# A change to a kernel

A Trainium2 kernel in raw Bass. Each change is traced through the code before it is run; then its result is given, and at the end why.

## The inputs

From the reference program:

~~~python
D_MODEL = 1024
BATCH = 1
SEQ = 1024
DEPTH = 1
GRID_W = 64
CTX_LEN = 256
HEAD_DIM = 64
A_HEADS = 8
A_KV_HEADS = 2
A_WINDOW = 128
A_BLOCK = 128
B_HEADS = 8
NA_MAX_KH = 8
NA_KW = 16
NA_ROW_BLOCK = 2
A_WIDTH = A_HEADS * HEAD_DIM
A_KV_WIDTH = A_KV_HEADS * HEAD_DIM
B_WIDTH = B_HEADS * HEAD_DIM
MIX_WIDTH = A_WIDTH + B_WIDTH
IN_COLS = A_WIDTH + 2 * A_KV_WIDTH + 3 * B_WIDTH
FFN_HIDDEN = -(-8 * D_MODEL // (3 * 256)) * 256
N_MOD = 6
ROPE_BASE = 10000.0
EPS = 1e-6
CHUNK = 64
D_MIX = D_MODEL
D_A = D_MIX // 2
D_B = D_MIX - D_A
A_HEADS_2 = 4
A_HEAD_DIM = D_A // A_HEADS_2
B_HEADS_2 = 4
B_DK = D_B // 2
B_DV = D_B
B_HEAD_K = B_DK // B_HEADS_2
B_HEAD_V = B_DV // B_HEADS_2
B_GATE_RANK = 16
B_GATE_TAU = 16.0
D_FF = 4 * D_MODEL
D_IN = 2 * D_A + 2 * B_DK + 2 * B_DV + B_GATE_RANK
_drawn_inputs = setup_inputs
def setup_inputs(seed=0):
    out = dict(first_inputs(seed))
    for name, value in second_inputs(seed + 1).items():
        if name != "x":
            out[name + "_2"] = value
    return out
def setup_inputs(seed=0):
    import zlib
    import numpy as np
    out = dict(_drawn_inputs(seed))
    spreads = {}
    factors = {'norm1_g': 4.218,
     'qn_a': 8.0,
     'kn_a': 8.0,
     'sink_a': 8.0,
     'qn_b': 8.0,
     'kn_b': 8.0,
     'rpb_b': 8.0,
     'on_a': 3.521,
     'on_b': 3.519,
     'norm2_g': 2.826,
     'gmlp_ln_g_2': 19.262,
     'gmlp_ln_b_2': 45.446,
     'gla_out_g_2': 10.122,
     'gmlp_bs_2': 8.0,
     'gmlp_out_g_2': 6.361,
     'post_mix_g_2': 2.957,
     'pre_ff_g_2': 2.773,
     'post_ff_g_2': 3.1}
    for name, (base, spread) in spreads.items():
        noise = np.random.default_rng([zlib.crc32(name.encode()), seed]).standard_normal(out[name].shape)
        drawn = base * np.exp(spread * noise) if base else spread * noise
        out[name] = __import__('jax').numpy.asarray(drawn.astype(out[name].dtype))
    for name, factor in factors.items():
        out[name] = (out[name] * factor).astype(out[name].dtype)
    return out
~~~

## The kernel

This version passes the check below. Parts that the changes do not touch are left out, as marked.

~~~python
from contextlib import ExitStack
import numpy as np
import concourse.bass as bass
from concourse import mybir
F32 = mybir.dt.float32
F32R = mybir.dt.float32r
ALU = mybir.AluOpType
ACT = mybir.ActivationFunctionType
AX_X = mybir.AxisListType.X
ds = bass.ds
P = 128
D = 1024
S = 1024
CTX = 256
NT = S // P
NC = CTX // P
KT = D // P
HD = 64
A_KV = 128
AW = 512
KVW = A_KV + AW
GRID = 64
PN = 256
# ... lines 24 to 26 left out
EPS = 1e-6
# ... lines 28 to 35 left out
def bcast(ap, axis, n):
    shape = list(ap.shape)
    return ap.unsqueeze(axis).broadcast_to(shape[:axis] + [n] + shape[axis:])
def program(nc, t, out):
# ... lines 40 to 53 left out
    ident = fixed("ident", [P])
# ... lines 55 to 62 left out
    neg_half = fixed("neg_half", [40])
# ... lines 64 to 68 left out
    hsum = fixed("hsum", [10, 4])
    hms = fixed("hms", [10, 4])
    hrs = fixed("hrs", [10, 4])
# ... lines 72 to 89 left out
    hsq = fixed("hsq", [2, PN])
# ... lines 91 to 96 left out
    k_nat = at("k_nat", [10, KVW], F32, k_off)
    v_nat = at("v_nat", [10, KVW], F32, v_off)
    xn_pair = [xn, at("xn_2", [2, D], F32, k_off)]
    vec_rows = at("vec_rows", [P], F32, k_off + 8192)
    vec_cols = at("vec_cols", [24], F32, k_off + 8704)
    mod_cols = at("mod_cols", [2, 16], F32, k_off + 8832)
    gain_cols = at("gain_cols", [2, KT], F32, k_off + 8960)
# ... lines 104 to 127 left out
    rpb_pad = nc.dram_tensor("rpb_pad", [RPAD + 8 * RPH + RPAD], F32, kind="Internal").ap()
    RPL = RPAD + 8 * RPH + RPAD
    rpb_skew = nc.dram_tensor("rpb_skew", [GRID * (RPL + 1)], F32, kind="Internal").ap()
    mod_dram = nc.dram_tensor("mod_dram", [4, D], F32, kind="Internal").ap()
    ctx = ExitStack()
    with ctx:
        ps = ctx.enter_context(nc.psum_tensor("ps", [P, 8, 512], F32))
        def sem(name):
            return ctx.enter_context(nc.semaphore(name))
        early_sems = []
        def early(name):
            early_sems.append(nc.alloc_semaphore(name=name))
# ... lines 140 to 146 stand in the diff
        cond_in, pe_consts_in = early("cond_in"), early("pe_consts_in")
        banks_clear = early("banks_clear")
        ready = sem("ready")
        cond_done = early("cond_done")
        part_done, part_evac, mod_done = early("part_done"), early("part_evac"), early("mod_done")
        w_landed, w_landed_2, w_hi_done, w_lo_done = sem("w_landed"), sem("w_landed_2"), sem("w_hi_done"), sem("w_lo_done")
        ss_done, ms_done, rs_done = sem("ss_done"), sem("ms_done"), sem("rs_done")
        xn_done, tr_done, th_done, tl_done = sem("xn_done"), sem("tr_done"), sem("th_done"), sem("tl_done")
        dense_done, dense_evac = sem("dense_done"), sem("dense_evac")
        hsum_done, hms_done, hrs_done = early("hsum_done"), early("hms_done"), early("hrs_done")
        modb_in, neg_done = early("modb_in"), early("neg_done")
        hn_done, hg_done, roped = early("hn_done"), early("hg_done"), early("roped")
        skewed, pad_done, bias_in = early("skewed"), early("pad_done"), early("bias_in")
# ... lines 160 to 181 left out
        def load_weights(sp, p, source, dst=None):
            if isinstance(p, int) and p in SECOND:
                if p > 1:
                    sp.wait_ge(w_lo_done, p - 1)
                sp.dma_start(stage_2[:, :].rearrange("p (k n) -> p k n", k=KT), source).then_inc(w_landed_2, 16)
# ... lines 187 to 191 left out
            sp.dma_start(stage_up() if dst is None else dst, source).then_inc(w_landed, 16)
# ... lines 193 to 221 left out
        def norm_tile(pool, j, before, width, groups=1):
# ... lines 223 to 226 left out
            pool.tensor_scalar(msq[:, cols], sumsq[:, cols], 1.0 / width, EPS, ALU.mult, ALU.add).then_inc(ms_done, 1)
# ... lines 228 to 230 left out
            pool.tensor_tensor(rstd[:, cols], msq[:, cols], neg_half[:, cols], ALU.pow).then_inc(rs_done, 1)
        def sum_tile(act, j, before, source):
# ... lines 233 to 236 left out
            act.activation(junk[:, :], source, ACT.Square, accum_out=sumsq[:, j:j + 1]).then_inc(ss_done, 1)
        def scale_tile(dve, j, b, before, source, gain):
            dve.wait_ge(rs_done, before + j + 1)
            if before:
                dve.wait_ge(tr_done, before + j - 1)
            dve.scalar_tensor_tensor(out=xn[:, b, :], in0=source, scalar=rstd[:, j:j + 1] if isinstance(j, int) else rstd[:, ds(j, 1)],
                                     in1=gain, op0=ALU.mult, op1=ALU.mult).then_inc(xn_done, 1)
# ... lines 244 to 246 left out
        def turned(b, bank0=4, step=2):
            return ps[:, bank0 + step * b:bank0 + step * b + 2, :].rearrange("p a (k n) -> p (a k) n", n=P)
        def turn_tile(pe, j, b, before, bank0=4, step=2):
            pe.wait_ge(xn_done, before + j + 1)
            if before:
                pe.wait_ge(tl_done, before + j - 1)
            for k in range(KT):
                mm = pe.transpose(ps[:, bank0 + step * b + k // 4, (k % 4) * P:(k % 4 + 1) * P],
                                  xn[:, b, k * P:(k + 1) * P], ident[:, :])
            mm.then_inc(tr_done, 1)
        def tile_cols(x, j):
            return x[:, :, j * P:(j + 1) * P] if isinstance(j, int) else x[:, :, ds(j * P, P)]
        def turned_hi(act, j, b, before, bank0=4, at=0, step=2):
            act.wait_ge(tr_done, before + 1)
            act.wait_ge(tr_done, before + j + 1)
            act.activation(tile_cols(ht_hi, j + at), turned(b, bank0, step), ACT.Copy).then_inc(th_done, 1)
        def turned_lo(dve, j, b, before, bank0=4, at=0, step=2):
            dve.wait_ge(th_done, before + j + 1)
            dve.tensor_tensor(tile_cols(ht_lo, j + at), turned(b, bank0, step), tile_cols(ht_hi, j + at).bitcast(F32), ALU.subtract).then_inc(tl_done, 1)
        def norms_pool(pool, n, before, width, groups=1):
            for j in range(n):
                norm_tile(pool, j, before, width, groups)
# ... lines 269 to 291 stand in the diff
            for b in range(2):
                dve.wait_ge(th_done, 2 * i + b + 1)
                dve.tensor_tensor(tile_cols(ht_lo, at + b), pair_rows(i, b), tile_cols(ht_hi, at + b).bitcast(F32), ALU.subtract).then_inc(tl_done, 1)
        def panel_used(p):
            if p < P_X:
                return dense_done, NC * (p + 1)
            if p < P_O:
                return dense_done, D_X + NT * (p - P_X + 1)
            return dense_done, D_O + NT * (p - P_O + 1)
        def split_hi(act, p, slot, used=None):
# ... lines 302 to 306 left out
            act.activation(w_hi[:, slot, :], staged(p)[:, :], ACT.Copy).then_inc(w_hi_done, 1)
# ... lines 308 to 310 left out
        def rows_pe(pe, p, slot, tiles, tiles_before, d0, lag=4, at=0, bank_of=None, weights=None):
# ... lines 312 to 314 left out
            for j in range(tiles):
                pe.wait_ge(tl_done, tiles_before + j + 1)
                if not isinstance(d0, int) or d0 + j >= lag:
                    pe.wait_ge(dense_evac, d0 + j + 1 - lag)
                bank = (bank_of or bank_of_row)(j)
# ... lines 320 to 324 left out
                mm.then_inc(dense_done, 1)
# ... lines 326 to 334 left out
        C_PANELS = [("k", 0, A_KV, 1, False), ("k", A_KV, PN, 3, False), ("k", A_KV + PN, PN, 3, False),
# ... lines 336 to 346 left out
        def heads_act(act, panel, p_next, tiles, t0, d0, sq0, bank0=0):
            kind, col, width, gain, _ = panel
            if p_next is not None:
                split_hi(act, p_next, p_next % 2)
            for j, b in each_tile(act, tiles):
                act.wait_ge(dense_done, d0 + 1)
                act.wait_ge(dense_done, d0 + j + 1)
                bank = ps[:, bank0 + b, 0:PN]
                if kind == "v":
                    act.activation(row_tile(v_nat, t0 + j, col, PN), bank, ACT.Copy).then_inc(dense_evac, 1)
                    continue
                if width < PN:
                    act.activation(row_tile(v_nat, t0 + j, 0, A_KV), bank[:, A_KV:PN], ACT.Copy)
                if kind == "q" and col < AW:
                    act.activation(row_tile(q_nat, t0 + j, 0, AW).rearrange("p (i j d) -> p i j d", j=2, d=HD)[:, :, col // PN, :],
                                   bank[:, 0:width].rearrange("p (i d) -> p i d", d=HD), ACT.Copy)
                else:
                    act.activation(row_tile(q_nat if kind == "q" else k_nat, t0 + j, col, width), bank[:, 0:width], ACT.Copy)
                if not (isinstance(j, int) and sq0 + j < 2):
                    act.wait_ge(hsum_done, sq0 + j - 1)
                act.activation(hsq[:, b % 2, 0:width], bank[:, 0:width], ACT.Square).then_inc(dense_evac, 1)
        def row_tile(nat, j, col, width):
            if isinstance(j, int):
                return nat[:, j, col:col + width]
            return nat[:, ds(j, 1), col:col + width].squeeze(1)
        def head_rows(panel, tiles, t0):
            kind, col, width, _, _ = panel
            if kind == "q" and col < AW:
                return q_nat[:, t0:t0 + tiles, 0:AW].rearrange("p t (i j d) -> p t i j d", j=2, d=HD)[:, :, :, col // PN, :]
            return (q_nat if kind == "q" else k_nat)[:, t0:t0 + tiles, col:col + width].rearrange("p t (h d) -> p t h d", d=HD)
# ... lines 377 to 380 left out
        def heads_dve(dve, panel, before, p_next, tiles, t0, d0, sq0, n, mods=None):
            if p_next is not None:
                split_lo(dve, p_next, p_next % 2)
            if before is not None:
                heads_scale(dve, before, tiles, t0, n - 1)
            kind, col, width, gain, _ = panel
            for j in range(tiles):
                if kind != "v":
                    dve.wait_ge(dense_evac, d0 + j + 1)
                    if j == 0 and n:
                        dve.wait_ge(hms_done, n)
                    dve.tensor_reduce(hsum[:, j, 0:width // HD],
                                      hsq[:, j % 2, 0:width].rearrange("p (h d) -> p h d", d=HD),
                                      AX_X, ALU.add).then_inc(hsum_done, 1)
                if mods is not None and j >= 4:
                    mods(j)
# ... lines 397 to 400 left out
        def pool_roots(pool, panel, tiles, n, sums):
            H = panel[2] // HD
            pool.wait_ge(hsum_done, sums)
            if n:
                pool.wait_ge(hrs_done, n)
            pool.tensor_scalar(hms[:, 0:tiles, 0:H], hsum[:, 0:tiles, 0:H], 1.0 / HD, EPS, ALU.mult, ALU.add).then_inc(hms_done, 1)
            pool.wait_ge(hms_done, n + 1)
            if n:
                pool.wait_ge(hn_done, n)
            half = neg_half[:, 0:tiles * H].rearrange("p (t h) -> p t h", h=H)
            pool.tensor_tensor(hrs[:, 0:tiles, 0:H], hms[:, 0:tiles, 0:H], half, ALU.pow).then_inc(hrs_done, 1)
        def pool_gains(pool, panel, tiles, t0, n):
            kind, col, width, gain, turn = panel
            H = width // HD
# ... lines 415 to 452 left out
        def modx_dve_part(dve, m):
            dve.wait_ge(modx_part, m + 1)
            if m == 0:
                dve.wait_ge(tl_done, T_O)
# ... lines 457 to 468 left out
        def keys_pe(pe):
            pe_turn_q(pe, 0, 0, 0)
            pe.wait_ge(dense_evac, D_O)
            pe.wait_ge(modx_row, 16)
            for j in range(10):
                if j >= 3:
                    pe.wait_ge(kt_lo, j - 2)
                for h in range(5):
                    col = A_KV + P * h if h < 4 else 0
                    mm = pe.transpose(ps[:, 2 * (j % 3) + h // 4, (h % 4) * P:(h % 4 + 1) * P], k_nat[:, j, col:col + P], ident[:, :])
                mm.then_inc(kt_tr, 1)
        def keys_act(act):
            act.wait_ge(*panel_used(P_O - 1))
            act_q(act, 0, 0, 0)
            for j in range(10):
                act.wait_ge(kt_tr, j + 1)
                act.activation(kt[:, :, 0, j * P:(j + 1) * P], turned_keys(j), ACT.Copy).then_inc(kt_hi, 1)
# ... lines 486 to 494 left out
        C_AT = NT - NC
        def pool_c(pool):
            for i in range(NT // 2):
                for j in (2 * i, 2 * i + 1):
# ... lines 499 to 508 stand in the diff
                    if b == 0 and 1 <= s < 4:
                        pair_turn(pe, s, q_nat[:, 2 * s - 2:2 * s, :])
            pair_turn(pe, 4, q_nat[:, 6:8, :])
        def act_c(act):
            def x_sums(i):
# ... lines 514 to 540 stand in the diff
            return 32 * ph + NB * i + n
        def quad(ph, i, n):
            return 8 * ph + 2 * i + n // 4
        def local(ph, n):
            if ph == A:
                first, last = max(n - 1, 0), min(n + 1, NT - 1)
                return first, P * (last - first + 1), first - (n - 1)
# ... lines 548 to 552 left out
        def chunks(ph, n):
            first, width, _ = local(ph, n)
            return [(NT, P), (NT + 1, P)] + [(first + c, min(P, width - c * P)) for c in range((width + P - 1) // P)]
        def joined(ph, n):
# ... lines 557 to 592 left out
        def pe_scores(pe, ph, i, n):
            u = unit(ph, i, n)
            first, width, _ = local(ph, n)
# ... lines 596 to 621 left out
        def pe_values(pe, ph, i, n):
# ... lines 623 to 628 left out
            for c, (tile, rows) in enumerate(every):
                for j in range(2):
                    col = HD * j if ph == A else A_KV + P * i + HD * j
# ... lines 632 to 666 left out
        def act_exp(act, ph, i, n, j):
            u = unit(ph, i, n)
            _, width, _ = local(ph, n)
# ... lines 670 to 674 left out
            act.activation(probs_s[:, j, first:8 + CTX + width], masked_s[:, j, first:8 + CTX + width], ACT.Exp, bias=low,
                           scale=-1.0, accum_out=den[:, n % 2, j, 0:1]).then_inc(exp_done, 1)
# ... lines 677 to 679 left out
        def act_p(act, ph, i, n):
# ... lines 681 to 684 left out
            cols, source = turned_p(ph, n)
# ... lines 686 to 722 left out
        def dve_min(dve, ph, i, n, j):
            u = unit(ph, i, n)
            first, width, at0 = local(ph, n)
# ... lines 726 to 733 left out
            both = ps[:, 2 * j:2 * j + 2, :].rearrange("p a n -> p (a n)")
# ... lines 735 to 754 left out
        def dve_p(dve, ph, i, n):
# ... lines 756 to 759 left out
            cols, source = turned_p(ph, n)
# ... lines 761 to 864 left out
        def out_scale(dve, j):
            dve.wait_ge(rs_done, T_O + j + 1)
            dve.wait_ge(tr_done, T_O + j - 1)
            dst, root = out_row[j % 2], [rstd[:, 2 * j + g:2 * j + g + 1] for g in range(2)]
# ... lines 869 to 904 left out
        def _(sp):
# ... lines 906 to 939 left out
        def _(pool):
            pool.memset(neg_half[:, :], -0.5).then_inc(ready, 1)
# ... lines 942 to 947 left out
        def _(pe):
# ... lines 949 to 952 left out
            pe.transpose(ps[:, 3, 0:24], vec_rows[0:24, :], ident[0:24, 0:24]).then_inc(vec_turned, 1)
            for j in range(8):
# ... lines 955 to 965 left out
                for e in range(2):
                    col = 2 * (2 * j + e)
                    pe.matmul(ps[:, 2, col:col + 2], mod_part[:, j % 2, e * P:(e + 1) * P], picks[:, :, 0], start=True, stop=True).then_inc(mod_done, 1)
            pe_c(pe)
            pe.wait_ge(dense_evac, D_X)
# ... lines 971 to 979 left out
            for _ in rows_pe(pe, P_X + 8, (P_X + 8) % 2, NT, T_X, D_X + NT * 8):
# ... lines 981 to 985 left out
        def _(act):
            act.wait_ge(cond_in, 32)
            act.activation(cond[:, :, :], cond[:, :, :], ACT.Silu).then_inc(cond_done, 1)
            act.wait_ge(ctx_landed, 16)
# ... lines 990 to 995 stand in the diff
                heads_act(act, panel, P_X + n + 1, NT, 0, D_X + NT * n, 6 + NT * n)
            for j in range(NT):
                act.wait_ge(dense_done, D_X + NT * 8 + j + 1)
                act.activation(v_nat[:, j, X_PANELS[8][1]:X_PANELS[8][1] + PN], ps[:, j % 4, 0:PN], ACT.Copy).then_inc(dense_evac, 1)
# ... lines 1000 to 1003 left out
        def _(dve):
# ... lines 1005 to 1020 left out
            dve.tensor_tensor(mod_cols[:, :, :], ps[:, 2, 0:32].rearrange("p (m w) -> p w m", w=2), bcast(vec_cols[:, 0:16], 1, 2),
                              ALU.add).then_inc(cols_done, 1)
            dve.wait_ge(cols_done, 1)
            dve.scalar_tensor_tensor(out=gain_cols[:, :, :], in0=mod_cols[:, :, KT:16], scalar=1.0, in1=bcast(vec_cols[:, 16:24], 1, 2),
                                     op0=ALU.add, op1=ALU.mult).then_inc(cols_done, 1)
            dve.wait_ge(cols_done, 2)
# ... lines 1027 to 1029 left out
            dve.wait_ge(consts_in, 16 * 8)
            for g in (0, 2):
                dve.tensor_scalar(head_gain[:, g, :], head_gain[:, g, :], -HD ** -0.5, None, ALU.mult).then_inc(neg_done, 1)
            dve.tensor_scalar(neg_sink[:, :], neg_sink[:, :], -1.0, None, ALU.mult).then_inc(neg_done, 1)
            n = 3
# ... lines 1035 to 1040 stand in the diff
                last, n = (panel, n + 1) if panel[0] != "v" else (None, n)
            keys_dve(dve)
            attention_dve(dve)
            last_dve(dve)
        done.close()
# ... lines 1046 to 1050 left out
        x1_dram = nc.dram_tensor("x1_dram", [S, D], F32, kind="Internal").ap()
        def units(base, *ns):
            return [base + 2048 * n for n in ns]
        P1, P2, P6, P5, P7, P3, P4 = range(7)
# ... lines 1055 to 1057 left out
        LOOK = 5
# ... lines 1059 to 1061 left out
        def seven(tag, n, kinds, w_up, w_down, rows_at, t_at, act_at, s_at, side_at, tiny_at, first=None):
# ... lines 1063 to 1137 left out
            def half(j, k):
# ... lines 1139 to 1157 left out
            def turn_block(pe, g, j):
# ... lines 1159 to 1165 left out
                source = (half(4 + j, 1), half(j, 0), half(4 + j, 0), half(4 + j, 1), half(j, 1))[g]
# ... lines 1167 to 1178 left out
            def block_lo(dve, g, j):
                dve.wait_ge(f.hi7, f0.hi7 + 4 + 4 * g + j + 1)
                dve.tensor_tensor(late_block(1, g, j), bank_late(4 * g + j), late_block(0, g, j).bitcast(F32), ALU.subtract).then_inc(f.lo7, 1)
            def mix_first(dve, j):
                a, c, d = half(j, 0), half(4 + j, 0), half(4 + j, 1)
                dve.wait_ge(f.turned, f0.turned + j + 1)
                dve.wait_ge(f.rows, f0.rows + 4 + j + 1)
                dve.tensor_tensor(a, c, a, ALU.subtract).then_inc(f.mixed, 1)
                dve.wait_ge(f.mixed, f0.mixed + 2 * j + 1)
                dve.tensor_tensor(c, d, c, ALU.subtract).then_inc(f.mixed, 1)
# ... lines 1189 to 1199 left out
            def load(sp, q):
                c, kind = q // per, q % per
                if q >= 2:
                    sp.wait_ge(f.w_lo, f0.w_lo + 7 * (q - 1))
                sp.dma_start(slot(q)[:, :, :], panel_of(t[w_up[kind]], c * PN)).then_inc(f.w_in[q % 2], 16)
# ... lines 1205 to 1209 left out
            def weight_hi(act, q, b):
                if b in (P6, P5, P7, P3):
                    act.wait_ge(f.w_sum, f0.w_sum + 4 * q + {P6: 2, P5: 1, P7: 3, P3: 4}[b])
                else:
                    act.wait_ge(f.w_in[q % 2], f0.w_in[q % 2] + 16 * (q // 2 + 1))
                if q:
                    act.wait_ge(f.made, f0.made + place_of(q - 1, {P6: P3, P3: P6}.get(b, b) if q == 1 else b) + 1)
                act.activation(w7_hi[w_at(q, b)][:, :, :], w_source(q, b), ACT.Copy).then_inc(f.w_hi, 1)
            def weight_lo(dve, q, b):
                dve.wait_ge(f.w_hi, f0.w_hi + place_of(q, b) + 1)
                dve.tensor_tensor(w7_lo[w_at(q, b)][:, :, :], w_source(q, b), w7_hi[w_at(q, b)][:, :, :].bitcast(F32), ALU.subtract).then_inc(f.w_lo, 1)
            def weight_sum(dve, q, i):
# ... lines 1222 to 1227 left out
                elif i == 1:
                    dve.wait_ge(f.w_sum, f0.w_sum + 4 * q + 1)
                    out, x, y, op = w_s2[:, :, :], w_s1[:, :, :], a11, ALU.subtract
                elif i == 2:
# ... lines 1232 to 1234 left out
                    dve.wait_ge(f.w_sum, f0.w_sum + 4 * q + 2)
                    dve.wait_ge(f.w_lo, f0.w_lo + 7 * q + 2)
                    out, x, y, op = a12, a12, w_s2[:, :, :], ALU.subtract
                dve.tensor_tensor(out, x, y, op).then_inc(f.w_sum, 1)
# ... lines 1239 to 1244 stand in the diff
                for _ in product_steps(pe, q, b):
                    pass
            def product_steps(pe, q, b):
                pe.wait_ge(f.w_lo, f0.w_lo + place_of(q, b) + 1)
                if q == 0:
# ... lines 1250 to 1257 stand in the diff
                        pe.wait_ge(f.kept, f0.kept + before + 1)
                    else:
                        pe.wait_ge(f.joined, f0.joined + 7 * before + JOINED[held])
                for k in range(4):
                    pe.matmul(bank(q, b), w7_hi[w_at(q, b)][:, k, :], x_of(0, b, k), start=(k == 0), stop=False)
                    pe.matmul(bank(q, b), w7_hi[w_at(q, b)][:, k, :], x_of(1, b, k), start=False, stop=False)
                    mm = pe.matmul(bank(q, b), w7_lo[w_at(q, b)][:, k, :], x_of(0, b, k), start=False, stop=(k == 3))
# ... lines 1265 to 1271 left out
            def keep(act, q):
                act.wait_ge(f.made, f0.made + place_of(q, P1) + 1)
                if q:
                    act.wait_ge(f.joined, f0.joined + 7 * (q - 1) + 2)
                act.activation(c1[:, :], bank(q, P1), ACT.Copy).then_inc(f.kept, 1)
            def join(dve, q, i):
# ... lines 1278 to 1292 left out
                else:
                    dve.wait_ge(f.joined, done + (0, 0, 2, 3, 4, 3, 5)[i])
                out, x, b = ((c11, c1[:, :], P2), (c21, c1[:, :], P6), (c12, c21, P5), (c21, c21, P7), (c22, c21, P5), (c12, c12, P3),
                             (c21, c21, P4))[i]
                dve.tensor_tensor(out, x, bank(q, b), ALU.add).then_inc(f.joined, 1)
            READY = (1, 5, 6, 7)
            def silu_of(act, c, i):
                part = parts(2 * c)[(0, 2, 3, 1)[i]]
                act.wait_ge(f.joined, f0.joined + 14 * c + READY[i])
                act.activation(part, part, ACT.Silu).then_inc(f.silu_done, 1)
            def square_of(act, c, i):
                part = parts(c)[(0, 2, 3, 1)[i]]
                act.wait_ge(f.joined, f0.joined + 7 * c + READY[i])
                act.activation(part, part, ACT.Relu).then_inc(f.silu_done, 1)
                act.wait_ge(f.silu_done, f0.silu_done + 4 * c + i + 1)
                act.activation(part, part, ACT.Square).then_inc(f.acted, 1)
            def gated_of(dve, c, i):
                place = (0, 2, 3, 1)[i]
                part = parts(2 * c + 1)[place]
                dve.wait_ge(f.joined, f0.joined + 14 * c + 7 + READY[i])
# ... lines 1313 to 1342 left out
            def tick_act(act, q, b):
# ... lines 1344 to 1347 left out
                elif b == P3:
                    step_act(act, 0)
                elif b == P4:
                    step_act(act, 1)
                    step_act(act, 2)
                for i in {P6: (0,), P3: (1,), P4: (2, 3)}.get(b, ()):
                    if gated and q % 2 == 0:
                        silu_of(act, q // 2, i)
                    elif not gated:
                        square_of(act, q, i)
            def tick_dve(dve, q, b):
# ... lines 1359 to 1365 stand in the diff
                    step_dve(dve, 0)
                elif b == P4:
                    step_dve(dve, 1)
                    step_dve(dve, 2)
                if gated and q % 2:
                    for i in {P2: (0,), P7: (1,), P3: (2,), P4: (3,)}.get(b, ()):
# ... lines 1372 to 1374 left out
                if q == Q - 1 and b == P4:
# ... lines 1376 to 1378 left out
            U = [at(f"{tag}_u{c}", [512], F32, ht + 2048 * od[c]) for c in range(n)]
            V = [at(f"{tag}_v{c}", [512], F32, ht + 2048 * ev[c]) for c in range(n)]
            B = [at(f"{tag}_b{i}", [512], F32, x) for i, x in enumerate(side_at)]
# ... lines 1382 to 1396 left out
            def step_sp(sp, s):
# ... lines 1398 to 1409 left out
                if i == 0:
                    sp.wait_ge(f.made, f0.made + 7 * (Q - 1) + (P5 if c < 8 else P3) + 1)
                    dst, src = U[c], w_rows(c, 0, 0)
                elif i in (1, 4):
                    dst, src = B[s % LOOK], w_rows(c, 0, 1)
                elif i == 2:
                    dst, src = V[c], w_rows(c, 1, 1)
                elif i == 5:
                    dst, src = V[c], w_rows(c, 1, 0)
# ... lines 1419 to 1440 left out
            def t_sum(dve, s):
                i, c = s // n, s % n
                if i in (1, 2, 4, 5):
# ... lines 1444 to 1447 left out
                    x, y, dst = {1: (B[s % LOOK], U[c], U[c]), 2: (V[c], U[c], U[c]), 4: (V[c], B[s % LOOK], V[c]),
# ... lines 1449 to 1462 left out
            def tile_mm(pe, s, j, last):
                i, c, r = s // n, s % n, s % 4
                bank, cols = down_bank(i, j), slice(j * P, (j + 1) * P)
# ... lines 1466 to 1552 left out
        def blocks_pe(pe, f, evac):
# ... lines 1554 to 1563 left out
            pe.wait_ge(dense_evac, evac)
# ... lines 1565 to 1604 left out
        def blocks_dve(dve, f):
            f.mix_first(dve, 2)
            for j in range(3):
                f.block_lo(dve, 0, j)
            f.mix_first(dve, 3)
            f.block_lo(dve, 0, 3)
            for j in range(4):
                f.block_lo(dve, 1, j)
            f.weight_lo(dve, 0, P7)
            for j in range(4):
# ... lines 1615 to 1623 stand in the diff
        f1 = seven("swiglu", CH1, "gu", ("w_gate", "w_up"), "w_down", k_off, (nat, nat + 16384, k_off + 32768),
                   (k_off + 8192, k_off), k_off + 16384, units(ht, 14, 24, 26, 28, 30), head_gain_at)
        def first_weights_act(act, f, before, behind):
            act.wait_ge(dense_done, before)
            for b in (P1, P2, P3, P5):
                f.weight_hi(act, 0, b)
        def first_weights_dve(dve, f):
            for i in range(3):
                f.weight_sum(dve, 0, i)
            f.weight_lo(dve, 0, P1)
            f.weight_lo(dve, 0, P2)
            f.weight_sum(dve, 0, 3)
            f.weight_lo(dve, 0, P3)
            f.weight_lo(dve, 0, P5)
# ... lines 1638 to 1649 left out
        def out_split_hi(act, x):
            act.wait_ge(*OUT_LANDED[x])
            if x in OUT_FREE:
                act.wait_ge(dense_done, OUT_FREE[x])
            act.activation(out_w(x)[0], OUT_STAGE[x][:, :], ACT.Copy).then_inc(w_hi_done, 1)
# ... lines 1655 to 1659 left out
        def out_tile(pe, h, i):
# ... lines 1661 to 1663 left out
            if h == 2:
                pe.wait_ge(tl_done, T_O + NT)
            else:
                pe.wait_ge(tl_done, T_O + first + i + 1)
                pe.wait_ge(dense_evac, D_O + 4 * h + i + 1 - 4)
# ... lines 1669 to 1771 left out
        def merge_dve(dve):
            def merge(h, i):
                x, first = OUT_PART[h]
                n, j = 4 * h + i, first + i
                cols = slice(OUT_COL[x] * PN, (OUT_COL[x] + 1) * PN)
                dve.wait_ge(dense_done, D_O + n + 1)
                if n == 0:
                    dve.wait_ge(g1_in, 16)
                if n >= 2:
                    dve.wait_ge(merged, n - 1)
                dve.tensor_tensor(tmp[:, n % 2, :], out_bank(h, i), mod_2[:, 0, cols], ALU.mult).then_inc(dense_evac, 1)
                dve.wait_ge(dense_evac, D_O + n + 1)
                if h in (0, 4):
                    dve.wait_ge(x_in[j], 32)
                dve.tensor_tensor(q_nat[:, j, cols], q_nat[:, j, cols], tmp[:, n % 2, :], ALU.add).then_inc(merged, 1)
# ... lines 1787 to 1837 left out
            merge(6, 0)
            out_split_lo(dve, 5)
            merge(6, 1)
            f1.row_lo(dve, 3)
            merge(6, 2)
            merge(6, 3)
            merge(7, 0)
            f1.weight_lo(dve, 0, P1)
            f1.weight_lo(dve, 0, P2)
            merge(7, 1)
            modulate(4)
            f1.weight_sum(dve, 0, 3)
            f1.weight_lo(dve, 0, P3)
# ... lines 1851 to 1858 stand in the diff
            blocks_dve(dve, f1)
        x2_dram = nc.dram_tensor("x2_dram", [S, D], F32, kind="Internal").ap()
        g2 = at("g2", [D], F32, k_off + 2048 * 16)
        gain_z = at("gain_z", [D], F32, k_off + 2048 * 18)
# ... lines 1863 to 1872 left out
        def load_x1(sp, m):
            j, h, _ = x2_part(m)
# ... lines 1875 to 1929 left out
        def swiglu_dve(dve):
# ... lines 1931 to 1939 left out
            def last(j):
# ... lines 1941 to 1980 left out
        VW = D // 2
        KW = D // 4
        RANK = 16
# ... lines 1984 to 1998 left out
        Z_PANELS = [(zv, 0, GELU), (zv, PN, GELU), (zu, 0, GELU), (zu, PN, GELU), (zq, 0, ACT.Copy), (zk, 0, ACT.Copy),
# ... lines 2000 to 2012 left out
        CH = 64
# ... lines 2014 to 2066 left out
        def project_pool(pool):
# ... lines 2068 to 2078 left out
            for g in range(8, 24):
# ... lines 2080 to 2083 left out
                j, half = g % 8, slice(PN * (g // 8 - 1), PN * (g // 8))
                pool.wait_ge(dense_evac, D_Z + NT * 7 + g + 1)
                pool.tensor_tensor(zg[:, j, half], zg[:, j, half], mix_gain[:, 1, half], ALU.mult).then_inc(zg_done, 1)
        def roots(pool, total, n_done, done_sem, step, ms, rs, width, calls=0):
# ... lines 2088 to 2092 left out
        def low_rank_pe(pe):
            pe.wait_ge(lr_split, 2)
            pe.wait_ge(dense_evac, D_Z + NT)
            for h in range(2):
                bank = ps[0:RANK, 4 + h, :]
# ... lines 2098 to 2159 left out
        def updates(pe, j):
# ... lines 2161 to 2167 left out
            for h in range(GH):
                for c in range(2):
                    rows = slice(CH * c, CH * c + CH)
                    dst = ps[CH * (h % 2):CH * (h % 2) + CH, 4 + c, (h // 2) * P:(h // 2 + 1) * P]
# ... lines 2172 to 2269 left out
        def between_act(act, g):
            if g in (2, 4):
                turned_qk(act, g // 2 - 1)
            if g % 2 and 7 <= g < 22:
# ... lines 2274 to 2282 left out
                for h in range(GH):
                    last = act.activation(junk[:, VW + h * P:VW + (h + 1) * P], ps[:, 6 + h % 2, (h // 2) * P:(h // 2 + 1) * P], ACT.Square,
                                          accum_out=o_sq[:, j, h:h + 1])
                last.then_inc(o_evac, 1)
        def evict_z(act, p, j):
            dst, col, fn = Z_PANELS[p]
            act.wait_ge(dense_done, D_Z + NT * p + j + 1)
            more = {"accum_out": vsum[:, p, j:j + 1]} if dst is zv else {}
            bank = upper_bank(j) if p == 0 else lower_pair(j) if p >= 7 else bank_of_row(j)
# ... lines 2292 to 2445 left out
        f2 = seven("ff", CH2, "h", ("w_ff1_2",), "w_ff2_2", nat, (k_off, k_off + 16384, k_off + 32768),
                   (nat, nat + 8192), nat + 16384, units(k_off, 16, 17, 18, 19, 20), head_gain_at + 96, f1)
# ... lines 2448 to 2589 left out
        def leave_dve(dve):
# ... lines 2591 to 2612 left out
            def add(k):
                dve.wait_ge(m_rs, k + 1)
                dve.wait_ge(dense_evac, D_M + all_parts(k))
                dve.wait_ge(x_in[k], 48)
                dve.scalar_tensor_tensor(out=x_res[:, k, :], in0=q_nat[:, k, :], scalar=rstd[:, 8 + k:9 + k], in1=x_res[:, k, :],
                                         op0=ALU.mult, op1=ALU.add).then_inc(added, 1)
            def scale(k):
                if k == 0:
                    dve.wait_ge(gg_in, 16)
                dve.wait_ge(f2.rs, f2.before.rs + k + 1)
                dve.wait_ge(added, k + 1)
                dve.scalar_tensor_tensor(out=f2.row(k), in0=x_res[:, k, :], scalar=f2.roots[:, k:k + 1], in1=gain_g[:, :],
                                         op0=ALU.mult, op1=ALU.mult).then_inc(f2.rows, 1)
# ... lines 2626 to 2666 left out
            f2.weight_lo(dve, 0, P1)
            f2.weight_lo(dve, 0, P2)
            evict(7, 1)
            f2.weight_sum(dve, 0, 3)
            add(4)
            evict(7, 2)
            f2.weight_lo(dve, 0, P3)
            f2.weight_lo(dve, 0, P5)
# ... lines 2675 to 2686 stand in the diff
        x3 = at("x3", [NT, D], F32, k_off)
        ge_in, e_scaled, e_done, out_stored = sem("ge_in"), sem("e_scaled"), sem("e_done"), sem("out_stored")
        e_sq, e_ms, e_rs, e_last = sem("e_sq"), sem("e_ms"), sem("e_rs"), sem("e_last")
        e_sum, e_part, e_mean, e_root = (
# ... lines 2691 to 2705 left out
        def ffn_pool(pool):
            for j in range(NT):
# ... lines 2708 to 2713 left out
                pool.tensor_scalar(e_mean[:, one], e_sum[:, one], 1.0 / D, EPS, ALU.mult, ALU.add).then_inc(e_ms, 1)
                pool.wait_ge(e_ms, steps + 1)
                pool.tensor_tensor(e_root[:, one], e_mean[:, one], neg_half[:, 0:1], ALU.pow).then_inc(e_rs, 1)
# ... lines 2717 to 2720 left out
        def ffn_act(act):
            def square(count, source, total):
                if count:
                    act.wait_ge(e_sq, count)
                act.activation(junk[:, 0:source.shape[1]], source, ACT.Square, accum_out=total).then_inc(e_sq, 1)
# ... lines 2726 to 2738 left out
        def ffn_dve(dve):
            def scale(j):
                dve.wait_ge(e_rs, j + 1)
                dve.scalar_tensor_tensor(out=f2.y[:, j, :], in0=f2.y[:, j, :], scalar=e_root[:, j:j + 1], in1=gain_e[:, :],
                                         op0=ALU.mult, op1=ALU.mult).then_inc(e_scaled, 1)
                dve.wait_ge(e_scaled, j + 1)
                dve.wait_ge(x_in[j], 64)
                dve.tensor_tensor(f2.y[:, j, :], f2.y[:, j, :], x3[:, j, :], ALU.add).then_inc(e_done, 1)
            def last(j):
# ... lines 2748 to 2763 left out
        with nc.Block() as block:
            @block.sync
            def _(sp):
# ... lines 2767 to 2772 left out
            def _(pool):
# ... lines 2774 to 2779 left out
            def _(pe):
# ... lines 2781 to 2786 left out
            def _(act):
# ... lines 2788 to 2793 left out
            def _(dve):
# ... lines 2795 to 2800 left out
    P=128
# ... lines 2802 to 2808 left out
    for half,pos in enumerate((tok//64,tok%64)):
# ... lines 2810 to 2843 left out
~~~

## The check

Each version is built for the chip and then run in the instruction-level simulator with its race detector on. The run must end, and the outputs must be finite and agree with the reference within bounds. A version can fail by a data race, a semaphore race, a deadlock, NaN or inf, wrong values, a read of memory that it has not written, or a refusal by the build. The simulator fills memory that was never written with NaN and refuses most reads of bytes that still belong to an earlier tile. The race detector takes semaphore waits and drains, with what follows from them, as order. Queue order serves between TensorE's matmuls and transposes, except in the row-tile case below; on another engine it does not order a compute instruction's write after an earlier compute instruction's read, whatever the distance. It also counts as data races, when nothing orders them, two engines on one PSUM bank and 32-partition quadrant, reads included; two matmuls from different row tiles of one tiling mode into one bank and quadrant; and two Pool instructions in which different Q7 cores both read or both write the same 16 partitions, the cores being counted from each operand's start partition. A wait on an engine's compute instruction covers its earlier compute instructions. Most reads of SBUF or PSUM bytes last written under another tensor's name are refused, padding included.

## Change 1, to the kernel above

~~~diff
--- before.py
+++ after.py
@@ -140,7 +140,7 @@
             return early_sems[-1]
         consts_in = early("consts_in")
         vec_in, vec_turned, vec_ready, cols_done = early("vec_in"), early("vec_turned"), early("vec_ready"), early("cols_done")
-        y_made = early("y_made")
+        y_made, y_shared = early("y_made"), early("y_shared")
         modw_in = [early(f"modw_in{j}") for j in range(8)]
         ctx_landed = early("ctx_landed")
         x_in = [sem(f"x_in{j}") for j in range(NT)]
@@ -269,23 +269,39 @@
         def pair_turn(pe, i, rows):
             if i:
                 pe.wait_ge(y_made, i)
+                pe.wait_ge(y_shared, i)
             for b in range(2):
                 pe.wait_ge(xn_done, 2 * i + b + 1)
                 for k in range(KT):
                     mm = pe.transpose(ps[:, 4 + 2 * b + k // 4, (k % 4) * P:(k % 4 + 1) * P], rows[:, b, k * P:(k + 1) * P], ident[:, :])
                 mm.then_inc(tr_done, 1)
+        def pair_column(i, k):
+            which = 1 if i == 0 else 0
+            both = ps[:, 4:8, :].rearrange("p (b a) (k n) -> p b (a k) n", b=2, n=P)
+            return xn_pair[i % 2][:, :, k * P:(k + 1) * P], both[:, :, k, :], gain_cols[:, which, k:k + 1], mod_cols[:, which, k:k + 1]
+        def vector_share(i):
+            return 4 if i == 0 else 6
         def pair_modulated(dve, i):
-            which = 1 if i == 0 else 0
             dve.wait_ge(tr_done, 2 * i + 2)
-            both = ps[:, 4:8, :].rearrange("p (b a) (k n) -> p b (a k) n", b=2, n=P)
-            for k in range(KT):
-                done_y = dve.tensor_scalar(xn_pair[i % 2][:, :, k * P:(k + 1) * P], both[:, :, k, :], gain_cols[:, which, k:k + 1],
-                                           mod_cols[:, which, k:k + 1], ALU.mult, ALU.add)
+            for k in range(vector_share(i)):
+                dst, source, gain, shift = pair_column(i, k)
+                done_y = dve.tensor_scalar(dst, source, gain, shift, ALU.mult, ALU.add)
             done_y.then_inc(y_made, 1)
+        def pair_shared(act, i):
+            act.wait_ge(tr_done, 2 * i + 2)
+            if i == 0:
+                act.wait_ge(cols_done, 2)
+            else:
+                act.wait_ge(tl_done, 2 * i - 2)
+            for k in range(vector_share(i), KT):
+                dst, source, gain, shift = pair_column(i, k)
+                done_y = act.activation(dst, source, ACT.Identity, bias=shift, scale=gain)
+            done_y.then_inc(y_shared, 1)
         def pair_rows(i, b):
             return xn_pair[i % 2][:, b, :].rearrange("p (k n) -> p k n", n=P)
         def pair_hi(act, i, at):
             act.wait_ge(y_made, i + 1)
+            act.wait_ge(y_shared, i + 1)
             for b in range(2):
                 act.activation(tile_cols(ht_hi, at + b), pair_rows(i, b), ACT.Copy).then_inc(th_done, 1)
         def pair_lo(dve, i, at):
@@ -499,10 +515,43 @@
                     norm_tile(pool, j, T_X, D)
                 for j in (2 * i, 2 * i + 1):
                     root_tile(pool, j, T_X, q_nat[:, j, :])
-                if i < 3:
-                    pool_roots(pool, C_PANELS[i], NC, i, NC * (i + 1))
+            pool.wait_ge(hsum_done, 3 * NC)
+            for s in range(3):
+                H = C_PANELS[s][2] // HD
+                pool.tensor_scalar(c_rows(hms, s), c_rows(hsum, s), 1.0 / HD, EPS, ALU.mult, ALU.add).then_inc(hms_done, 1)
+            for s in range(3):
+                H = C_PANELS[s][2] // HD
+                pool.wait_ge(hms_done, s + 1)
+                half = neg_half[:, 0:NC * H].rearrange("p (t h) -> p t h", h=H)
+                pool.tensor_tensor(c_rows(hrs, s), c_rows(hms, s), half, ALU.pow).then_inc(hrs_done, 1)
             for s in range(3):
                 pool_gains(pool, C_PANELS[s], NC, NT, s)
+        def c_rows(x, s):
+            return x[:, NC * s:NC * s + NC, 0:C_PANELS[s][2] // HD]
+        def c_evict(act, s, j):
+            kind, col, width, _, _ = C_PANELS[s]
+            n, bank = NC * s + j, ps[:, 2 * (s % 2) + j, 0:PN]
+            act.wait_ge(dense_done, n + 1)
+            if kind == "v":
+                act.activation(row_tile(v_nat, NT + j, col, PN), bank, ACT.Copy).then_inc(dense_evac, 1)
+                return
+            if width < PN:
+                act.activation(row_tile(v_nat, NT + j, 0, A_KV), bank[:, A_KV:PN], ACT.Copy)
+            act.activation(row_tile(k_nat, NT + j, col, width), bank[:, 0:width], ACT.Copy)
+            if n >= 2:
+                act.wait_ge(hsum_done, n - 1)
+            act.activation(hsq[:, j, 0:width], bank[:, 0:width], ACT.Square).then_inc(dense_evac, 1)
+        def c_sum(dve, s, j):
+            kind, _, width, _, _ = C_PANELS[s]
+            if kind != "v":
+                dve.wait_ge(dense_evac, NC * s + j + 1)
+                dve.tensor_reduce(hsum[:, NC * s + j, 0:width // HD], hsq[:, j, 0:width].rearrange("p (h d) -> p h d", d=HD),
+                                  AX_X, ALU.add).then_inc(hsum_done, 1)
+        def c_scales(dve):
+            for s in range(3):
+                rows = head_rows(C_PANELS[s], NC, NT)
+                dve.wait_ge(hrs_done, s + 1)
+                dve.tensor_tensor(rows, rows, bcast(c_rows(hrs, s), 3, HD), ALU.mult).then_inc(hn_done, 1)
         def pe_c(pe):
             for s in range(5):
                 for b in rows_pe(pe, s, s % 2, NC, T_C, NC * s, lag=4, at=C_AT, bank_of=lambda j, s=s: ps[:, 2 * (s % 2) + j, 0:PN]):
@@ -514,27 +563,27 @@
                 for j in (2 * i, 2 * i + 1):
                     act.wait_ge(x_in[j], 16)
                     sum_tile(act, j, T_X, q_nat[:, j, :])
+            x_sums(0)
             for s in range(5):
                 split_hi(act, s + 1, (s + 1) % 2)
-                if s == 0:
-                    x_sums(0)
-                else:
-                    if s < 4:
-                        pair_hi(act, s, 2 * s - 2)
-                heads_act(act, C_PANELS[s], None, NC, NT, NC * s, NC * s, bank0=2 * (s % 2))
                 if s < 3:
                     x_sums(s + 1)
+                c_evict(act, s, 0)
+                if 1 <= s < 4:
+                    pair_shared(act, s)
+                    pair_hi(act, s, 2 * s - 2)
+                c_evict(act, s, 1)
+            pair_shared(act, 4)
             act.wait_ge(dense_done, D_X)
             pair_hi(act, 4, 6)
         def dve_c(dve):
-            last, n = None, 0
             for s in range(5):
                 split_lo(dve, s + 1, (s + 1) % 2)
+                c_sum(dve, s, 0)
                 if s:
                     pair_modulated(dve, s)
                     pair_lo(dve, s, 2 * s - 2)
-                heads_dve(dve, C_PANELS[s], last, None, NC, NT, NC * s, NC * s, n)
-                last, n = (C_PANELS[s], n + 1) if C_PANELS[s][0] != "v" else (None, n)
+                c_sum(dve, s, 1)
         A, B = 0, 1
         NB = NT
         def unit(ph, i, n):
@@ -990,6 +1039,7 @@
             for j in range(NC):
                 sum_tile(act, j, T_C, ctx_in[:, j, :])
             split_hi(act, 0, 0)
+            pair_shared(act, 0)
             pair_hi(act, 0, C_AT)
             act_c(act)
             for n, panel in enumerate(X_PANELS[:8]):
@@ -1035,6 +1085,8 @@
             last = None
             for q, panel in enumerate(X_PANELS):
                 def mods(j, q=q):
+                    if q == 0 and j == 4:
+                        c_scales(dve)
                     m = 2 * q + (j - 4) // 2
                     (modx_dve_part if j in (4, 6) else modx_dve_row)(dve, m)
                 heads_dve(dve, panel, last, P_X + q + 1 if q < 8 else None, NT, 0, D_X + NT * q, 6 + NT * q, n, mods if q < 8 else None)
@@ -1239,6 +1291,8 @@
             def bank(q, b):
                 if q == 0:
                     return ps[:, (0, 1, 7, 3, 0, 2, 4)[b], :]
+                if q == 1 and b in (P1, P2):
+                    return ps[:, 5 + b, :]
                 return ps[:, (7 * q + b) % 4, :]
             JOINED = {P2: 1, P6: 2, P5: 5, P7: 4, P3: 6, P4: 7}
             def product(pe, q, b):
@@ -1250,8 +1304,10 @@
                     pe.wait_ge(f.lo7, f0.lo7 + {P1: 4, P2: 4, P3: 8, P5: 12, P7: 16, P6: 20, P4: 24}[b])
                     if b == P7:
                         pe.wait_ge(f.kept, f0.kept + 1)
-                elif q == 1 and b < 4:
-                    pe.wait_ge(f.joined, f0.joined + JOINED[(P5, P7, P2, P3)[b]])
+                elif q == 1 and b in (P1, P2):
+                    pe.wait_ge(f.lo7, f0.lo7 + 24)
+                elif q == 1 and b < P4:
+                    pe.wait_ge(f.joined, f0.joined + JOINED[{P6: P2, P5: P3, P7: P5, P3: P7}[b]])
                 else:
                     before, held = (7 * q + b - 4) // 7, (7 * q + b - 4) % 7
                     if held == P1:
@@ -1359,7 +1415,8 @@
                 for i in {P2: (0,), P6: (1,), P5: (2,), P7: (3, 4), P3: (5,), P4: (6,)}.get(b, ()):
                     join(dve, q, i)
                 if q + 1 < Q:
-                    weight_lo(dve, q + 1, b)
+                    if q or b not in (P1, P2):
+                        weight_lo(dve, q + 1, b)
                     if q and b in (P1, P2, P6, P5):
                         weight_sum(dve, q + 1, {P1: 0, P2: 1, P6: 2, P5: 3}[b])
                 elif b == P3:
@@ -1615,9 +1672,14 @@
                 f.block_lo(dve, 2, j)
             f.weight_lo(dve, 0, P6)
             f.weight_lo(dve, 0, P4)
-            for g in (3, 4):
-                for j in range(4):
-                    f.block_lo(dve, g, j)
+            for j in range(4):
+                f.block_lo(dve, 3, j)
+            f.block_lo(dve, 4, 0)
+            f.weight_lo(dve, 1, P1)
+            f.block_lo(dve, 4, 1)
+            f.weight_lo(dve, 1, P2)
+            f.block_lo(dve, 4, 2)
+            f.block_lo(dve, 4, 3)
             for q in range(f.Q):
                 for b in range(7):
                     f.tick_dve(dve, q, b)
@@ -1851,8 +1913,8 @@
             f1.weight_lo(dve, 0, P5)
             merge(7, 2)
             modulate(5)
+            merge(7, 3)
             f1.mix_first(dve, 0)
-            merge(7, 3)
             modulate(6)
             f1.mix_first(dve, 1)
             modulate(7)
@@ -2675,12 +2737,12 @@
             add(5)
             evict(7, 3)
             scale(4)
-            f2.mix_first(dve, 0)
             add(6)
             scale(5)
+            add(7)
+            f2.mix_first(dve, 0)
+            scale(6)
             f2.mix_first(dve, 1)
-            add(7)
-            scale(6)
             scale(7)
             blocks_dve(dve, f2)
         gain_e = at("gain_e", [D], F32, rope_at)
~~~

### Trace

1. Hunks in order.
 - Semaphores: `y_shared` is added.
 - Pair functions: `pair_turn` also waits on `y_shared`. `pair_modulated` keeps columns 0 to `vector_share(i)` - 1. The new `pair_shared` does the rest on ScalarE, reading PSUM banks 4 to 7 and writing `xn_pair`. `pair_hi` waits on both counts.
 - Pool: the three context `pool_roots` calls become batched work on rows `NC * s` of `hsum`, `hms`, `hrs`.
 - New helpers `c_rows`, `c_evict`, `c_sum`, `c_scales` touch `hsq`, `hsum_done`, `dense_evac`, `hn_done`.
 - `act_c` and `dve_c` are reordered. `pair_shared(act, 0)` precedes `pair_hi(act, 0, C_AT)`. `c_scales` runs at q = 0, j = 4.
 - `seven`: banks for q = 1, P1 and P2 become 5 and 6, with new waits. `weight_lo(1, P1/P2)` moves into `blocks_dve`.
 - Two local reorders of `merge`, `mix_first`, `add` and `scale`.

2. Which banks does `pair_column` give? `ps[:, 4:8, :].rearrange("p (b a) (k n) -> p b (a k) n", b=2, n=P)` splits four banks into b = 0, 1 and a = 0, 1, with four 128-column blocks per bank. Combined index k = 4a + block. Columns k = 0..3 lie in banks 4 and 6; k = 4..7 lie in banks 5 and 7. This agrees with `pair_turn`, which writes bank `4 + 2 * b + k // 4`.

3. Pair 0: `vector_share(0)` is 4. VectorE reads k = 0..3, banks 4 and 6. ScalarE reads k = 4..7, banks 5 and 7. No bank is shared. ScalarE's gain and shift come from `gain_cols` and `mod_cols`, written by VectorE under `cols_done`; `act.wait_ge(cols_done, 2)` covers both. Pair 0 is clean.

4. Pair 1: `vector_share(1)` is 6. VectorE reads k = 0..5; its k = 4 and k = 5 instructions read banks 5 and 7, blocks 0 and 1. ScalarE reads k = 6 and 7, which are banks 5 and 7, blocks 2 and 3. All 128 partitions take part on both sides. The addresses differ, but the Trainium skill's PSUM page says that two engines in one bank and quadrant collide even on disjoint columns and even when both only read. Does a wait separate them?

5. Waits before VectorE's k = 4: `split_lo(2)`, `c_sum(1, 0)` with `dense_evac` 3, and `dve.wait_ge(tr_done, 4)`. Waits before ScalarE's k = 6: `c_evict(1, 0)` with `dense_done` 3 and `hsum_done` 1, then `act.wait_ge(tr_done, 4)` and `act.wait_ge(tl_done, 0)`, the last one void. `tr_done` 4 comes from TensorE and releases both sides alike. ScalarE does not wait for `y_made` 2 until `pair_hi`, after its shared reads. VectorE never waits for `y_shared`; its next wait on ScalarE is `th_done` in `pair_lo`. `dense_evac` 3 is ScalarE's completion before `pair_shared(1)`, so it orders nothing after it. No path joins VectorE k = 4, 5 with ScalarE k = 6, 7 in either direction.

6. A middle trip, pair 2: VectorE has `tr_done` 6; ScalarE has `tr_done` 6 and `tl_done` 2. `tl_done` 2 is the end of pair 0's low halves, before `pair_modulated(2)`. The same banks are open on both sides. Last trip, pair 4: ScalarE runs `pair_shared` after `c_evict(4, 1)`, with `tr_done` 10 and `tl_done` 6; VectorE's panel 4 has kind "v" if it follows the count of three key panels, so `c_sum` does nothing. Again neither waits for the other. The fault recurs for pairs 1 to 4.

7. Is `xn_pair` reuse safe? `pair_shared(i)` overwrites the buffer of pair i - 2. Its last readers are `pair_hi(i - 2)`, earlier on ScalarE and covered by `pair_lo`'s `th_done` wait, and `pair_lo(i - 2)`, whose second increment makes `tl_done` 2i - 2. That is exactly the wait printed. Then `pair_turn(i + 1)` overwrites the banks only after `y_made` and `y_shared` reach i + 1.

8. Head sums. `c_sum` fills rows 0 to 5 of `hsum`, within the ten rows; Pool waits for `hsum_done` 6 and reads those rows with each panel's own H. `hsq[:, j]` is rewritten at n = 2 after `hsum_done` 1, its reader. X panel 0 starts with n = 3 and waits `hms_done` 3 before writing `hsum` row 0. `pool_roots` for n = 3 waits `hrs_done` 3 and `hn_done` 3, so `hms` is not overwritten before the powers have read it and `hrs` not before `c_scales`.

9. Does delaying `hn_done` hang Pool? `c_scales` needs `hrs_done` 1 to 3, which Pool gives before the context gains. VectorE reaches j = 4 of q = 0 on loads, on TensorE and ScalarE progress and on Pool's `hms_done` 3, which Pool gives before the context gains. Pool's x roots precede this in `pool_c`, so no cycle shows. The body of `pool_gains` is left out.

10. Does the new act and VectorE order hang? At s = 1, `c_evict(1, 1)` follows `pair_hi(1)`, which needs `y_made` 2, hence `tr_done` 4. TensorE issues `pair_turn(1)` within panel 1 at b = 0 without needing `c_evict(1, 1)`. At s = 4, `pair_hi` awaits `dense_done` D_X, given by panel 4 without VectorE's pair 4. No cycle appears in the printed lines.

11. Banks of `seven` at q = 1: P6 uses (7 + 2) % 4 = 1, held by q = 0's P2; P5 uses 2, held by P3; P7 uses 3, held by P5; P3 uses 0, held by P7. The dictionary names exactly these. P4 uses 1, and the general formula gives q = 1's P6, which used 1. P1 and P2 use 5 and 6 after `lo7` 24, the end of the late blocks' low halves. `bank_late` is left out, as is the ScalarE issue order that must place `weight_hi(1, P1)` early enough; nothing printed decides those. The tail reorders of `merge`, `add` and `scale` keep each call's own waits.

12. Forecast: the earliest and certain fault is at pair 1, where VectorE k = 4, 5 and ScalarE k = 6, 7 read banks 5 and 7 in the same quadrants with no order in either direction. The 4-column split of pair 0 fell on a bank boundary; the 6-column split does not. The race detector counts reads too, so a PSUM bank conflict is expected before anything in the later stages matters.

Verdict before the run: it fails with a data race (chance of passing: 4 in 100).

### Result

The version failed with a data race.

~~~text
PsumBankConflict: PSUM bank conflict (core 0): DVE READ(ps) and the earlier Activation READ(ps) both use PSUM bank 5, partitions 0-31, and nothing orders them: the earlier instruction is Activation instruction #28 and engine DVE is only synchronized with Activation instructions through #26.
Prior Instruction I-5043 : ACT Activation out=[dt.float32@xn_2_83_set+896:[[2048, 128], [1024, 2], [1, 128]]] in=[dt.float32@ps_set+2944:[[4096, 128], [1024, 2], [1, 128]], dt.float32@mod_cols_86_set+7:[[32, 128], [1, 1]], dt.float32@gain_cols_87_set+7:[[16, 128], [1, 1]], 0] func=ActivationFunctionType.Identity  update:S[y_shared]++1
Current Instruction I-6766 : DVE TensorScalarPtr out=[dt.float32@xn_2_83_set+512:[[2048, 128], [1024, 2], [1, 128]]] in=[dt.float32@ps_set+2560:[[4096, 128], [1024, 2], [1, 128]], dt.float32@gain_cols_87_set+4:[[16, 128], [1, 1]], dt.float32@mod_cols_86_set+4:[[32, 128], [1, 1]]] op0=AluOpType.mult reverse0=False op1=AluOpType.add reverse1=False apply_transpose=False is_tensor_scalar_addr=False is_scalar_tensor_tensor=False is_tensor_tensor_scan=False negate_second_output=False 
~~~

## Trying a fix

Steps 4 and 5 name it: `ps` offset 2944 is pair 1's k = 7 on Activation, 2560 is k = 4 on DVE, both bank 5, ordered only through #26, not #28. Splitting every pair at column 4 separates the banks and keeps the engines independent.

~~~diff
--- before.py
+++ after.py
@@ -281,5 +281,5 @@
             return xn_pair[i % 2][:, :, k * P:(k + 1) * P], both[:, :, k, :], gain_cols[:, which, k:k + 1], mod_cols[:, which, k:k + 1]
         def vector_share(i):
-            return 4 if i == 0 else 6
+            return 4
         def pair_modulated(dve, i):
             dve.wait_ge(tr_done, 2 * i + 2)
~~~

For every pair VectorE now reads only banks 4 and 6, ScalarE only 5 and 7; destination columns stay disjoint, and no semaphore count changes. ScalarE writes four columns instead of two, under the same `tl_done` and `y_shared` waits. The patch takes no new space. The main risk is a second fault that this early stop hid, likeliest around `weight_lo(dve, 1, P1)` and the q = 1 banks, whose ScalarE and TensorE partners are left out. Chance of passing: 66 in 100.

The patched version passed the check.

The pass confirms that a split at column 4 for every pair removes the conflict in the simulator; the patched version was not run on a chip. It cures the fault and adds no wait: both engines may still read PSUM at the same time, in different banks. It gives up the six-to-two share of pairs 1 to 4. Waiting for `y_made` in `pair_shared` before its reads would also order them, at the cost of that overlap.

## Why change 1 failed

The rule is the one step 4 takes from the Trainium skill's PSUM page: order is owed per bank and quadrant, not per address, and two reads count. That page reports ScalarE and VectorE reads colliding on trn2, mostly with wrong data, so a chip can return wrong values when the reads overlap. Before change 1 VectorE read all eight columns alone, and `y_made` held back the next `pair_turn`.

The trace in hindsight. Steps 3 to 5 decided it, and they hold: a split at column 4 falls on the bank boundary, and a split at 6 does not. Step 5's reading that `dense_evac` 3 orders nothing after it fits the gap that the message reports. Step 1 says that `pair_shared` reads banks 4 to 7; its columns, from 4 or 6 up, lie in banks 5 and 7 alone, as steps 3 and 4 find. Step 9 left `pool_gains` open, and step 11 left `bank_late` and the ScalarE issue order open. The patched version keeps those parts and passes, so the first fault hid no second one that the check finds.

To carry over. When two engines use parts of one PSUM result, map each engine's part to banks and 32-partition quadrants for every value of the split. Require that they share no bank and quadrant, or that a wait orders them, even where both only read.
